# Hybrid attention and state-space layer with gated residual and layer norm

A Trainium2 kernel in raw Bass, and a series of changes to it. Each change is traced through the code, then its result is given.

Each engine runs its own program, and semaphores order them; `Chain.link` makes an engine wait for its own previous instruction. The tensor engine forms the fp32 products of the projections from three matmuls on high and low parts, which the scalar, Pool and vector engines split off. The output projection runs 32 steps `n` through a ring of four buffers, two halves of 16 steps, with four row tiles per half, each in two PSUM banks. For each of eight row tiles the vector engine applies gate and residual and takes statistics, the scalar engine computes the deviation and writes the normalised tile into one of four `yn` slots, and the vector engine and Pool apply gain and bias to the left and right columns. The sync engine stores each tile once `y_final` and `y_final_pool` count it, the last tile half by half.

## The inputs

The reference program's inputs, by name, type and shape:

~~~text
x: float32 [1, 1024, 1024]
c: float32 [1, 1024]
positions: int32 [1, 1024]
w_ada: float32 [1, 1024, 3072]
b_ada: float32 [1, 3072]
w_in: float32 [1, 1024, 4304]
q_norm_g: float32 [1, 384]
w_qb: float32 [1, 384, 1536]
kv_norm_g: float32 [1, 256]
w_kvb: float32 [1, 256, 2048]
conv_w: float32 [1, 4, 1536]
conv_b: float32 [1, 1536]
dt_bias: float32 [1, 16]
a_log: float32 [1, 16]
d_skip: float32 [1, 16]
ssm_norm_g: float32 [1, 1024]
w_out: float32 [1, 2048, 1024]
ln_g: float32 [1, 1024]
ln_b: float32 [1, 1024]
~~~

## The kernel

This version passes the check below. Parts that the changes do not touch are left out, as marked.

~~~python
from contextlib import ExitStack
import numpy as np
import concourse.bass as bass
from concourse import mybir
F32 = mybir.dt.float32
F32R = mybir.dt.float32r
I32 = mybir.dt.int32
ALU = mybir.AluOpType
ACT = mybir.ActivationFunctionType
AX = mybir.AxisListType
P = 128
D = 1024
S = 1024
KT = D // P
HB = 512
NHALF = S // HB
HEADS = 8
ROPE = 64
QW = 192
QLT = 3
KLT = 2
LAT = QLT + KLT
SSM_H = 16
NST = 8
CONVT = 12
TAPS = 4
CHUNKS = S // P
W_KV_ROPE = 640
W_ZATT = 704
W_XBC = 1728
W_DT = 3264
W_ZSSM = 3280
Z_ATT0 = 5
Z_SSM0 = 13
C_CONVW, C_CONVB, C_QG, C_KVG, C_SG, NVEC = 24, 72, 84, 87, 89, 97
ALPHA = 2.0 ** 0.25
RMS_EPS = 1e-6
LN_EPS = 1e-5
SCALE = 192.0 ** -0.5
NEG = -1.0e30
MAGIC = 12582912.0
# ... lines 42 to 44 left out
RT = 4
RING = 4
TURNED = (0, 1, 2, 3, 4, 6, 8, 10)
DT0, AC0 = 64, 96
B0 = 64
R_HI, R_LO, R_SEL, NROPEC = 4, 5, 6, 14
def build_layer(nc, x, c, pos, w_ada, b_ada, w_in, qg, w_qb, kvg, w_kvb, conv_w, conv_b, dt_bias,
                a_log, d_skip, ssmg, w_out, ln_g, ln_b, const_in, out):
    scr = nc.dram_tensor("proj_scratch", [21, P, S], F32).ap()
    scy = nc.dram_tensor("ssm_scratch", [NST, P, S], F32).ap()
    scg = nc.dram_tensor("ssm_gated_scratch", [NST, P, S], F32).ap()
    sco = nc.dram_tensor("attn_scratch", [HEADS, P, S], F32).ap()
    ctx = ExitStack()
    with ctx:
        def at(offset, spec):
            made = []
            for name, shape, dt in spec:
                made.append(nc.alloc_sbuf_tensor_at(name, shape, dt, offset=offset))
                offset += -(-int(np.prod(shape[1:])) * 4 // 32) * 32
            return made, offset
        def sem(name):
            return ctx.enter_context(nc.semaphore(name))
# ... lines 67 to 108 left out
        MX, OW = HB * 4, D * 4
# ... lines 110 to 119 left out
        bank = [ctx.enter_context(nc.psum_tensor(f"bank{i}", [P, 2, HB], F32)) for i in range(4)]
        def bk(i):
            return bank[i // 2][:, i % 2, :]
        FIRST = (2, 3, 0, 1, 4, 5, 6, 7, 8, 9)
        def unit_at(u, h):
            return FIRST.index(u) if isinstance(h, int) and h == 0 else u
        def unit_bank(u, h):
            if isinstance(h, int) and h == 0:
                return bk(4 + FIRST.index(u) % 4)
            return bk(6) if u in (1, 3) else bk(7)
        HW_PART = (slice(0, 768), slice(768, 1280))
# ... lines 131 to 228 left out
        ow_in = [sem(f"ow_in{q}") for q in range(RING)]
        gated_mixed = sem("gated_mixed")
        e_hi = sem("e_hi")
        e_split = sem("e_split")
        o_mm = sem("o_mm")
        bank_done = sem("bank_done")
        left_done = sem("left_done")
        res_ready = sem("res_ready")
        res_in = sem("res_in")
        ln_in = sem("ln_in")
        rs_ready = sem("rs_ready")
        norm_ready = sem("norm_ready")
        root_ln = sem("root_ln")
        stat_ready = sem("stat_ready")
        var_ready = sem("var_ready")
        gain_ready = sem("gain_ready")
        y_final = sem("y_final")
        y_final_pool = sem("y_final_pool")
        done = [sem(f"out_stored{q}") for q in range(RT)]
        block = ctx.enter_context(nc.Block())
        class Chain:
            def __init__(self, eng, s):
                self.eng, self.s, self.n, self.base = eng, s, 0, 0
            def link(self, ins):
                ins.then_inc(self.s, 1)
                self.n += 1
                self.eng.wait_ge(self.s, self.base + self.n)
            def loop(self, i, per):
                self.start, self.per = self.n, per
                self.base, self.n = self.start + per * i, 0
            def end(self, count):
                assert self.n == self.per, (self.n, self.per)
                self.base, self.n = 0, self.start + self.per * count
        RIGHT, LEFT = slice(HB, D), slice(0, HB)
        def dt_columns(w):
            return w[:, 0, :, ROPE:P].rearrange("p k (r h) -> p k r h", h=16)
        def u_low(eng, k):
            eng.wait_ge(uf_ready, k + 1)
            return eng.tensor_tensor(ul[:, k, :], uf[:, k % 2, :], uh[:, k, :].bitcast(F32), ALU.subtract)
        def rope_sum(eng, h):
            eng.wait_ge(qr_swapped, 32 * h + 32)
            eng.tensor_tensor(ta[:], ta[:], tb[:], ALU.add).then_inc(qr_sum, 1)
        def rope_low(eng, b, h):
            qr = hd[b][4]
            eng.wait_ge(qr_hi, h + 1)
            eng.tensor_tensor(qr[64:128, :], ta[64:128, :], qr[64:128, :].bitcast(F32),
                              ALU.subtract).then_inc(qr_ready, 1)
        w3 = w_in[0].rearrange("(k p) n -> p k n", p=P)
        @block.sync
        def _(sp):
# ... lines 279 to 289 left out
            def small_inputs():
                for dst, src in (
                    (gate_b[:], b_ada[0, 2 * D:3 * D].partition_broadcast(P)),
                    (dsr[:], d_skip[0].partition_broadcast(P)),
                    (rcst[:], const_in),
                    *[(dst[o:o + 16], src[0].rearrange("(h a) -> h a", a=1))
                      for dst, src in ((dtb, dt_bias), (alg, a_log)) for o in range(DT0, P, 16)],
                ):
                    sp.dma_start(dst, src).then_inc(small_in, 16)
# ... lines 299 to 314 left out
            def address(v):
                return v if isinstance(v, int) else sp.snap(v)
            def load_tile(p, col, wait):
                src = w3[:, :, bass.ds(address(col), P)]
                if wait is not None:
                    sp.wait_ge(w_split, wait)
                sp.dma_start(wraw[:, p], src).then_inc(w_in_sem[p], 16)
            def store_z(tile, p, i):
                dst = scr[bass.ds(address(i), 1)]
                sp.wait_ge(proj_evac, tile)
                sp.dma_start(dst, ost[:, p, :]).then_inc(z_out[p], 16)
            def store_y(i):
                col = address(i * P)
                sp.wait_ge(y_evac, 4 * i + 4)
                sp.dma_start(scy[:, :, bass.ds(col, P)].rearrange("j p l -> p j l"), xd[:]).then_inc(y_out, 16)
# ... lines 330 to 370 left out
            def latent(t):
                sp.wait_ge(w_split, 33 + t if t < 2 else 34)
                if t >= 2:
                    sp.wait_ge(lat_split, t - 1)
                sp.dma_start(wraw[:, t % 2], scr[t].rearrange("p (k n) -> p k n", n=P)).then_inc(lat_in[t % 2], 16)
# ... lines 376 to 391 left out
            def swap_q(h):
                sp.wait_ge(hp_evac, 2 if isinstance(h, int) and h == 0 else 10 * h + 4)
                sp.dma_start(tb[0:64], ta[64:128]).then_inc(qr_swapped, 16)
                sp.dma_start(tb[64:128], ta[0:64]).then_inc(qr_swapped, 16)
            swap_q(0)
            def mixed_and_weights(n):
                q, half, kt = n % RING, n // 16, n % 16
                if n >= RING:
                    sp.wait_ge(e_split, 2 * (n - RING) + 2)
                sp.dma_start(owr[q][:], w_out[0, kt * P:(kt + 1) * P, :]).then_inc(ow_in[q], 16)
                if kt == HEADS - 1:
                    sp.wait_ge(o_out, 16 * HEADS)
                src = sco[kt] if kt < HEADS else scg[kt - HEADS]
                sp.dma_start(mxr[q][:], src[:, half * HB:(half + 1) * HB]).then_inc(mx_in[q], 16)
# ... lines 406 to 428 left out
            def store_rows(s):
                sp.wait_ge(y_final, s + 1)
                sp.wait_ge(y_final_pool, s + 1)
                sp.dma_start(out[0, s * P:(s + 1) * P, :], yn[:, s % RT, :]).then_inc(done[s % RT], 16)
            head_weights(1, 1)
            head_io(0, True)
            with sp.Fori(1, HEADS - 2) as h:
                head_io(h, True)
            head_io(HEADS - 2, True)
            head_io(HEADS - 1, False)
            for n in range(4, 32):
                mixed_and_weights(n)
                if n == 8:
                    sp.wait_ge(pv_ready, 2 * HEADS)
                    sp.dma_start(res[:], x[0].rearrange("(s p) d -> p s d", p=P)).then_inc(res_in, 16)
                    sp.dma_start(lgb[:], ln_g[0].partition_broadcast(P)).then_inc(ln_in, 16)
                    sp.dma_start(lbb[:], ln_b[0].partition_broadcast(P)).then_inc(ln_in, 16)
                if 26 <= n < 30:
                    store_rows(n - 26)
            for s in range(RT, CHUNKS - 1):
                store_rows(s)
            for ready, r in ((y_final_pool, RIGHT), (y_final, LEFT)):
                sp.wait_ge(ready, CHUNKS)
                sp.dma_start(out[0, S - P:S, r], yn[:, RT - 1, r]).then_inc(done[RT - 1], 16)
            for q in range(RT):
                sp.wait_ge(done[q], 48 if q == RT - 1 else 32)
        @block.gpsimd
        def _(pool):
            ch = Chain(pool, poolc)
            ch.link(pool.memset(ident[:], 0.0))
            pool.affine_select(ident[:], ident[:], pattern=[[-1, P]], compare_op=ALU.not_equal, fill=1.0,
                               base=0, channel_multiplier=1).then_inc(consts, 1)
            ch.link(pool.memset(mask_qk[:], 0.0))
            pool.affine_select(mask_qk[:], mask_qk[:], pattern=[[-1, P]], compare_op=ALU.is_ge, fill=NEG,
                               base=0, channel_multiplier=1).then_inc(consts, 1)
            ch.link(pool.memset(mask_ls[:], 0.0))
            pool.affine_select(mask_ls[:], mask_ls[:], pattern=[[1, P]], compare_op=ALU.is_ge, fill=NEG,
                               base=0, channel_multiplier=-1).then_inc(consts, 1)
            pool.memset(ones[:], 1.0).then_inc(consts, 1)
            def split_tile(p, tile):
                pool.wait_ge(w_hi, tile + 1)
                pool.tensor_tensor(wl[:, p], wraw[:, p], wh[:, p].bitcast(F32), ALU.subtract).then_inc(w_split, 1)
            pool.wait_ge(w_hi, 1)
            pool.tensor_tensor(wl[:, 0, :, 0:ROPE], wraw[:, 0, :, 0:ROPE], wh[:, 0, :, 0:ROPE].bitcast(F32), ALU.subtract)
            pool.tensor_tensor(dt_columns(wl), wraw[:, 0, :, ROPE:ROPE + 16].unsqueeze(2).to_broadcast([P, KT, 4, 16]),
                               dt_columns(wh).bitcast(F32), ALU.subtract).then_inc(w_split, 1)
            split_tile(1, 1)
            for k in range(KT - 2):
# ... lines 477 to 486 left out
            with pool.Fori(0, CHUNKS) as i:
# ... lines 488 to 492 left out
                split_tile(1, 2 * i + 19)
            def weights_low(h, part):
                r = HW_PART[part]
                pool.wait_ge(hw_hi, 2 * h + part + 1)
                pool.tensor_tensor(hwl[:, r], hwr[:, r], hwh[:, r].bitcast(F32), ALU.subtract).then_inc(hw_split, 1)
            for t in range(LAT):
                if t == 2:
# ... lines 500 to 503 left out
                pool.tensor_tensor(lo, wraw[:, t % 2].rearrange("p k n -> p (k n)"), hi.bitcast(F32),
                                   ALU.subtract).then_inc(lat_split, 1)
            def ssm_tile(h, g):
                pool.wait_ge(y_in, 16 * h + 16)
                pool.wait_ge(zy_in, 16 * h + 16)
                pool.tensor_tensor(rl[:, 1, :], rl[:, 1, :], rl[:, 0, :], ALU.mult).then_inc(yg_ready, 1)
                pool.wait_ge(yg_ready, h + 1)
                ch.link(pool.tensor_tensor(rl[:, 0, :], rl[:, 1, :], rl[:, 1, :], ALU.mult))
                pool.tensor_tensor(sqa[:, g, :], sqa[:, g, :], rl[:, 0, :], ALU.add).then_inc(sqa_ready, 1)
            def rope_query(b, h):
                rope_sum(pool, h)
                rope_low(pool, b, h)
                pool.wait_ge(qr_ready, h + 1)
            def gain_right(s):
                pool.wait_ge(norm_ready, s + 1)
                v = yn[:, s % RT, RIGHT]
                ch.link(pool.tensor_tensor(v, v, lgb[:, RIGHT], ALU.mult))
                pool.tensor_tensor(v, v, lbb[:, RIGHT], ALU.add).then_inc(y_final_pool, 1)
            def beside_head(h, b):
                weights_low(h + 1, 1)
                ssm_tile(h, 0 if not isinstance(h, int) else h // 4)
                rope_query(1 - b, h + 1)
                if not (isinstance(h, int) and h == HEADS - 2):
                    weights_low(h + 2, 0)
            weights_low(1, 0)
            pool.wait_ge(y_evac, 4 * CHUNKS)
            ch.link(pool.memset(sqa[:], 0.0))
            ch.loop(0, 2)
            with pool.Fori(0, 2) as pair:
                ch.base, ch.n = ch.start + 2 * pair, 0
                for b in range(2):
                    beside_head(2 * pair + b, b)
            ch.end(2)
            for h in range(4, 7):
                beside_head(h, h % 2)
            ssm_tile(7, 1)
            pool.wait_ge(ln_in, 32)
            for s in range(CHUNKS - 1):
                gain_right(s)
            pool.wait_ge(gain_ready, 1)
            v = yn[:, RT - 1, RIGHT]
            pool.tensor_tensor(v, v, lbb[:, RIGHT], ALU.add).then_inc(y_final_pool, 1)
        @block.tensor
        def _(pe):
            def three(dst, ah, al, bh, bl, start, stop):
                pe.matmul(dst, ah, bh, start=start, stop=False)
                pe.matmul(dst, ah, bl, start=False, stop=False)
                return pe.matmul(dst, al, bh, start=False, stop=stop)
            pe.wait_ge(consts, 4)
            def modulation(k):
                pe.wait_ge(ada_acc, k + 1)
                for part in range(2):
                    mm = pe.matmul(bk(6)[:, 2 * k + part:2 * k + part + 1], acc[:, k % 2, part * P:(part + 1) * P],
                                   ones[:, 0:1], start=True, stop=True)
                mm.then_inc(mod_mm, 1)
            def x_transposes(k):
                pe.wait_ge(x_in[k], 16)
                if k >= 1:
                    pe.wait_ge(uf_ready, k)
                for s in range(CHUNKS):
                    m = pe.transpose(bk(4 + s // 4)[:, (s % 4) * P:(s % 4 + 1) * P],
                                     xin[:, s, k * P:(k + 1) * P], ident[:])
                m.then_inc(xt_ready, 1)
            def proj_mm(p, n, k, start, stop):
                r = slice(n * HB, (n + 1) * HB)
                return three(bk(2 * p + n), wh[:, p, k, :], wl[:, p, k, :],
                             uh[:, k, r], ul[:, k, r], start, stop)
# ... lines 571 to 589 left out
            def proj_tile(p, tile):
                pe.wait_ge(w_split, tile + 1)
                for n in range(NHALF):
                    pe.wait_ge(proj_evac, 2 * tile + n - 3)
                    for k in range(KT):
                        mm = proj_mm(p, n, k, k == 0, k == KT - 1)
                    mm.then_inc(proj_ready, 1)
# ... lines 597 to 612 left out
            with pe.Fori(4, 9) as j:
                for p in range(2):
                    proj_tile(p, 2 * j + p)
            def proj_part(p, n, part, tile):
                if part == 0:
                    if n == 0:
# ... lines 619 to 657 left out
                def fill(count):
                    for _ in range(count):
                        p, n, part = next(parts)
                        proj_part(p, n, part, 2 * c + 18 + p)
# ... lines 662 to 757 left out
            def values(g, b, h, fill):
                vh, vl = hd[b][5:]
                if g == 0:
                    pe.wait_ge(hp_evac, 10 * h + (14 if fill else 10))
                pe.wait_ge(pt_split, 12 * h + (4, 12)[g])
                if not (isinstance(h, int) and h == 0 and g == 0):
# ... lines 764 to 770 left out
            def gated_sum(u):
                if u == 0:
                    pe.wait_ge(sqa_ready, HEADS)
                    pe.wait_ge(hp_evac, 10 * HEADS)
                else:
                    pe.wait_ge(sr_copied, u)
                pe.matmul(bk(7), ones[:], sqa[:, u // 2, (u % 2) * HB:(u % 2 + 1) * HB], start=True,
                          stop=True).then_inc(sr_mm, 1)
            def out_rows(n, s, cols=(0, 1)):
                q, half, kt = n % RING, n // 16, n % 16
                if s == 0:
                    pe.wait_ge(e_split, 2 * n + 2)
                if n == 0:
                    for ready, value in (((exp_done, 63),), ((exp_done, 64),), ((pt_split, 96),),
                                         ((o_ready, 16), (sr_copied, 4)))[s]:
                        pe.wait_ge(ready, value)
                if n == 16:
                    pe.wait_ge(res_ready, s + 1)
                rows = slice(s * P, (s + 1) * P)
                for col in cols:
                    c = slice(col * HB, (col + 1) * HB)
                    mm = three(bk(2 * s + col), mxh[q][:, rows], mxl[q][:, rows], owh[q][:, c], owl[q][:, c],
                               kt == 0, kt == 15)
                if cols == (0,):
                    if kt == 15:
                        mm.then_inc(left_done, 1)
                elif kt == 15:
                    mm.then_inc(bank_done, 1)
                elif s == RT - 1:
                    mm.then_inc(o_mm, 1)
# ... lines 801 to 835 left out
            gated_sum(0)
            out_rows(0, 2)
            gated_sum(1)
            out_rows(1, 2)
            gated_sum(2)
            out_rows(2, 2)
            gated_sum(3)
            out_rows(0, 3)
            out_rows(1, 3)
            out_rows(3, 2)
            out_rows(2, 3)
            out_rows(3, 3)
            for n in range(RING, 28):
                for s in range(RT):
                    out_rows(n, s)
            for s, cols in ((0, (0, 1)), (1, (0, 1)), (2, (0, 1)), (3, (0,)), (3, (1,))):
                for n in range(28, 32):
                    out_rows(n, s, cols)
        @block.scalar
        def _(act):
            ch = Chain(act, actc)
            act.wait_ge(w_in_sem[0], 32)
            act.activation(wh[:, 0, :, 0:ROPE], wraw[:, 0, :, 0:ROPE], ACT.Copy)
            act.activation(dt_columns(wh), wraw[:, 0, :, ROPE:ROPE + 16].unsqueeze(2).to_broadcast([P, KT, 4, 16]),
                           ACT.Copy).then_inc(w_hi, 1)
            act.wait_ge(w_in_sem[1], 16)
            act.activation(wh[:, 1], wraw[:, 1], ACT.Copy).then_inc(w_hi, 1)
            act.wait_ge(colv_ready, 1)
            for k in range(KT):
                act.wait_ge(mod_mm, k + 1)
                for part in range(2):
                    j = 8 * part + k
                    m = act.activation(modc[:, j:j + 1], bk(6)[:, 2 * k + part:2 * k + part + 1], ACT.Identity,
                                       bias=colv[:, j:j + 1])
# ... lines 870 to 877 left out
            def high(p, arrived, tile):
                act.wait_ge(w_in_sem[p], arrived)
                if not isinstance(tile, int) or tile >= 2:
                    act.wait_ge(proj_ready, 2 * tile - 2)
                act.activation(wh[:, p], wraw[:, p], ACT.Copy).then_inc(w_hi, 1)
            def evac(tile, p, dst):
                for n in range(NHALF):
                    act.wait_ge(proj_ready, 2 * tile + n + 1)
                    act.activation(dst[:, n * HB:(n + 1) * HB], bk(2 * p + n), ACT.Copy).then_inc(proj_evac, 1)
# ... lines 887 to 889 left out
            for n in range(NHALF):
                r = slice(n * HB, (n + 1) * HB)
                act.wait_ge(proj_ready, 4 * 0 + 1 + n)
                act.activation(dtv[DT0:P, r], bk(n)[DT0:P], ACT.Identity,
                               bias=dtb[DT0:P]).then_inc(dt_v, 1)
                act.activation(ost[0:ROPE, 0, r], bk(n)[0:ROPE], ACT.Copy).then_inc(proj_evac, 1)
            evac(1, 1, qk[:, 0, :])
            act.activation(small[DT0:P, 0:1], alg[DT0:P], ACT.Exp)
            act.wait_ge(dt_abs, 1)
            ch.link(act.activation(dtw[DT0:P], dtw[DT0:P], ACT.Exp))
            act.activation(dtw[DT0:P], dtw[DT0:P], ACT.Ln, bias=1.0).then_inc(dt_log, 1)
            for t in range(2, 6):
                evac(t, t % 2, qk[:, t - 1, :])
# ... lines 903 to 913 left out
            def conv_tile(j, p, free, before):
                if free:
                    act.wait_ge(conv_done, j - 1)
                evac(j + 6, p, xr[:, p, 3:3 + S])
                high(p, 16 * (j // 2 + 5) + (16 if p == 0 else 0), j + 8)
                if before is not None:
                    act.wait_ge(conv_done, j)
                    act.activation(cx[:, before, :], cx[:, before, :], ACT.Silu).then_inc(silu_done, 1)
# ... lines 922 to 924 left out
            for g in range(2):
                act.activation(rb[:, g, :], bank[2 + g][:].rearrange("p a b -> p (a b)"), ACT.Sqrt,
                               bias=rcst[:, 3:4], scale=1.0 / (384, 256)[g]).then_inc(root_ready, 1)
            with act.Fori(1, 6) as j2:
                for p in range(2):
# ... lines 930 to 938 left out
            def z_half(i, p, n):
                act.wait_ge(proj_ready, 4 * i + 36 + 2 * p + n + 1)
                if n == 0:
                    act.wait_ge(z_out[p], 16 * i + 16)
                act.activation(ost[:, p, n * HB:(n + 1) * HB], bk(2 * p + n), ACT.Silu).then_inc(proj_evac, 1)
            def exp_rows(r, c):
                act.wait_ge(acb_ready, 4 * c + r + 1)
                act.activation(exa[:, r % 2, :], bk(4 + r % 2), ACT.Exp).then_inc(exa_ready, 1)
            def exp_decay(r, c):
                act.wait_ge(arg_ready, 4 * c + r + 1)
                act.activation(dec[:, r % 2, :], dec[:, r % 2, :], ACT.Exp).then_inc(dec_ready, 1)
            def chunk(c, more):
# ... lines 951 to 981 left out
                if more:
                    high(1, 16 * c + 176, 2 * c + 21)
            def weights_high(h, part):
                r = HW_PART[part]
                if part == 0:
                    act.wait_ge(hw_in, 64 * h + 64)
                if not isinstance(h, int) or h > 0:
                    act.wait_ge(hp_ready, 10 * h - (6, 2)[part])
                act.activation(hwh[:, r], hwr[:, r], ACT.Copy).then_inc(hw_hi, 1)
            def latent_high(t):
                hi = qlh[:, t, :] if t < QLT else ckh[:, t - QLT, :]
                act.wait_ge(lat_in[t % 2], 16 * (t // 2 + 1))
                act.activation(hi, wraw[:, t % 2].rearrange("p k n -> p (k n)"), ACT.Copy).then_inc(lat_hi, 1)
# ... lines 995 to 1014 left out
            def qr_high(b, h):
                act.wait_ge(qr_sum, h + 1)
                act.activation(hd[b][4][:], ta[:], ACT.Copy).then_inc(qr_hi, 1)
            def probs(i, b, h):
                act.wait_ge(s_max, 8 * h + i + 1)
                if not (isinstance(h, int) and h == 0 and i < 2):
                    act.wait_ge(pt_ready, 12 * h + (-2, 0, 1, 2, 3, 4, 6, 8)[i])
                n = (i + 1) * P
                act.activation(prob[:, i % 2, 0:n], bank[i % 2][:].rearrange("p a b -> p (a b)")[:, 0:n], ACT.Exp,
                               bias=small[:, 8 + i % 2:9 + i % 2], scale=SCALE,
                               accum_out=small[:, 12 + i % 2:13 + i % 2]).then_inc(exp_done, 1)
            def turned_high(i, h):
                for t0 in range(0, i + 1, 4):
# ... lines 1028 to 1037 left out
            def gated_copy(u):
                act.wait_ge(sr_mm, u + 1)
                act.activation(rs[:, u // 2, (u % 2) * HB:(u % 2 + 1) * HB], bk(7), ACT.Identity, bias=rcst[:, 3:4],
                               scale=1.0 / HB).then_inc(sr_copied, 1)
            def out_high(n):
                q = n % RING
                if n == 0:
                    act.wait_ge(hp_ready, 10 * HEADS)
                if n == 3:
                    act.wait_ge(pv_ready, 2 * HEADS - 2)
                if n >= RING:
                    m = n - RING
                    if m % 16 == 15:
                        act.wait_ge(bank_done, RT)
                    else:
                        act.wait_ge(o_mm, m - m // 16 + 1)
                act.wait_ge(ow_in[q], 16 * (n // RING + 1))
                act.activation(owh[q][:], owr[q][:], ACT.Copy).then_inc(e_hi, 1)
                act.wait_ge(mx_in[q], 16 * (n // RING + 1))
                if n % 16 >= HEADS:
                    act.wait_ge(mx_norm, 8 * (n // 16) + n % 16 - 7)
                act.activation(mxh[q][:], mxr[q][:], ACT.Copy).then_inc(e_hi, 1)
            def head(h, b, fill, more=True):
                for i in range(8):
# ... lines 1062 to 1088 left out
            head(0, 0, True)
            with act.Fori(0, 2) as hp:
                head(2 * hp + 1, 1, True)
                head(2 * hp + 2, 0, True)
            head(5, 1, True)
            head(6, 0, True, False)
            head(7, 1, False)
            for u in range(4):
                gated_copy(u)
            def gated_root():
                act.wait_ge(sr_inverse, 4)
                act.activation(rs[:].rearrange("p g s -> p (g s)"), rs[:].rearrange("p g s -> p (g s)"), ACT.Sqrt
                               ).then_inc(rs_ready, 1)
            def deviation(s):
                act.wait_ge(stat_ready, s + 1)
                act.activation(bns[:, s, 16:17], bns[:, s, 13:14], ACT.Sqrt, bias=small[:, 20:21]).then_inc(root_ln, 1)
            def centred(s):
                act.wait_ge(var_ready, s + 1)
                if s >= RT:
                    act.wait_ge(done[s % RT], 16)
                for r in ((slice(0, D),) if s < CHUNKS - 1 else (RIGHT, LEFT)):
                    act.activation(yn[:, s % RT, r], res[:, s, r], ACT.Identity, bias=bns[:, s, 18:19],
                                   scale=bns[:, s, 17:18]).then_inc(norm_ready, 1)
            for n in range(4, 32):
                out_high(n)
                if n == 7:
                    gated_root()
                if 20 <= n < 24:
                    deviation(n - 20)
                if 21 <= n < 25:
                    centred(n - 21)
            for s in range(RT, CHUNKS):
                deviation(s)
                centred(s)
        @block.vector
        def _(dve):
            ch = Chain(dve, dvec)
            dve.memset(small[:, 20:21], LN_EPS)
            dve.wait_ge(c_in, 16)
            def scaled_sum(dst, w):
                ch.link(dve.tensor_scalar(dst, w(0), ccol[:, 0:1], None, ALU.mult))
                for t in range(1, KT):
                    ins = dve.scalar_tensor_tensor(dst, w(t), ccol[:, t:t + 1], dst, ALU.mult, ALU.add)
                    if t < KT - 1:
                        ch.link(ins)
                return ins
            for k in range(KT):
                dve.wait_ge(ada_in[k % 4], 32 * (k // 4 + 1))
                if k >= 2:
                    dve.wait_ge(mod_mm, k - 1)
                scaled_sum(acc[:, k % 2, :], lambda t, k=k: wada[:, k % 4, t, :]).then_inc(ada_acc, 1)
                if k == 0:
                    dve.wait_ge(colv_mm, 1)
                    ch.link(dve.tensor_copy(colv[:], bk(7)[:, 0:NVEC]))
                    dve.tensor_scalar(colv[:, 8:16], colv[:, 8:16], 1.0, None, ALU.add).then_inc(colv_ready, 1)
            for k in (KT - 2, KT - 1):
                u_low(dve, k).then_inc(u_split_last, 1)
            dve.wait_ge(w_hi, 3)
            dve.wait_ge(w_split, 2)
            dve.tensor_tensor(wl[:, 0], wraw[:, 0], wh[:, 0].bitcast(F32), ALU.subtract).then_inc(w_split, 1)
            ch.link(dve.memset(cx[:, 12, :], 0.0))
            dve.wait_ge(small_in, 16 * 11)
# ... lines 1151 to 1159 left out
            for k in range(CHUNKS):
                r = slice(k * P, (k + 1) * P)
                dve.tensor_tensor_scan(cx[AC0:AC0 + 16, 12, r], ones[d16, 0:P], dtv[d16, r], 0.0, ALU.mult, ALU.add)
                dve.tensor_tensor_scan(twice[:, r], ones[AC0:P, 0:P], dtv[AC0:P, r], 0.0, ALU.mult,
                                       ALU.add).then_inc(dt_done, 1)
            dve.wait_ge(dt_done, CHUNKS)
            ch.link(dve.tensor_copy(ach[rows], twice))
# ... lines 1167 to 1187 left out
            dve.wait_ge(kr_swapped, 32)
            dve.tensor_tensor(ropex, ropex, ropes, ALU.add).then_inc(kr_sum, 1)
            dve.wait_ge(krh_ready, 1)
            dve.tensor_tensor(krl[:], ropex, krh[:].bitcast(F32), ALU.subtract).then_inc(kr_ready, 1)
            dve.wait_ge(kr_ready, 1)
            dve.wait_ge(gate_mm, 1)
# ... lines 1194 to 1201 left out
            ch.link(dve.tensor_tensor(sqs, qk[:, 4, :], qk[:, 4, :], ALU.mult))
            dve.tensor_tensor(rb[:, 1, :], rb[:, 1, :], sqs, ALU.add).then_inc(sq_ready, 1)
            for p in range(2):
                ch.link(dve.memset(xr[:, p, 0:3], 0.0))
            def conv(j, p, taps, bias, dst):
                dve.wait_ge(proj_evac, 2 * j + 14)
                ch.link(dve.tensor_scalar(dst, xr[:, p, 3:3 + S], taps(3), bias, ALU.mult, ALU.add))
                for k in (2, 1):
                    ch.link(dve.scalar_tensor_tensor(dst, xr[:, p, k:k + S], taps(k), dst, ALU.mult, ALU.add))
                dve.scalar_tensor_tensor(dst, xr[:, p, 0:S], taps(0), dst, ALU.mult, ALU.add).then_inc(conv_done, 1)
            for j in range(2):
                conv(j, j, lambda k, j=j: colv[:, C_CONVW + 12 * k + j:C_CONVW + 12 * k + j + 1],
# ... lines 1214 to 1234 left out
            def ssd_round(r, c):
# ... lines 1236 to 1241 left out
                dve.tensor_tensor(cdv[:, 1, 4 * r:4 * r + 4], bk(4 + r % 2)[:, P - 1:HB:P],
                                  bdt[:, AC0 - DT0 + 4 * r:AC0 - DT0 + 4 * r + 4], ALU.subtract).then_inc(arg_ready, 1)
                dve.tensor_copy(cdv[:, 0, 4 * r:4 * r + 4], exa[:, r % 2, P - 1:HB:P])
                if r >= 2:
# ... lines 1246 to 1253 left out
            def y_out_round(r, c):
                dve.wait_ge(y_ready, 4 * c + r + 1)
                if r == 0:
                    dve.wait_ge(xd_ready, c + 1)
                v = bk(6 + r % 2)[:, 0:2 * P].rearrange("p (j l) -> p j l", j=2)
                dve.tensor_tensor(xd[:, 2 * r:2 * r + 2, :], v, xd[:, 2 * r:2 * r + 2, :], ALU.add).then_inc(y_evac, 1)
# ... lines 1260 to 1300 left out
            def lo_part(u, b, h):
# ... lines 1302 to 1307 left out
                if u < 2:
                    dve.tensor_tensor(qnl[:, r], unit_bank(u, h), qnh[:, r].bitcast(F32), ALU.subtract).then_inc(hp_evac, 1)
                elif u < 4:
                    dve.wait_ge(hp_ready, 10 * h + unit_at(u, h) + 1)
# ... lines 1312 to 1314 left out
                elif u < 6:
                    dve.tensor_tensor(knl[:, r], unit_bank(u, h), knh[:, r].bitcast(F32), ALU.subtract).then_inc(hp_evac, 1)
                elif u >= 8:
                    t = 4 * (u - 8)
                    dve.tensor_tensor(vl[:, t:t + 4, :], unit_bank(u, h).rearrange("p (t v) -> p t v", v=P),
                                      vh[:, t:t + 4, :].bitcast(F32), ALU.subtract).then_inc(hp_evac, 1)
            def row_max(i, h):
                dve.wait_ge(s_ready, 8 * h + i + 1)
                v = bank[i % 2][:].rearrange("p a b -> p (a b)")
                ch.link(dve.tensor_tensor(v[:, i * P:(i + 1) * P], v[:, i * P:(i + 1) * P], mask_qk[:], ALU.add))
                ch.link(dve.tensor_reduce(small[:, 4 + i % 2:5 + i % 2], v[:, 0:(i + 1) * P], AX.X, ALU.max))
                if not (isinstance(h, int) and h == 0 and i < 2):
                    dve.wait_ge(exp_done, 8 * h + i - 1)
                dve.tensor_scalar(small[:, 8 + i % 2:9 + i % 2], small[:, 4 + i % 2:5 + i % 2], -SCALE, None,
                                  ALU.mult).then_inc(s_max, 1)
            def normalise(i, h):
                dve.wait_ge(exp_done, 8 * h + i + 1)
                ch.link(dve.reciprocal(small[:, 16 + i % 2:17 + i % 2], small[:, 12 + i % 2:13 + i % 2]))
                n = (i + 1) * P
                dve.tensor_scalar(prob[:, i % 2, 0:n], prob[:, i % 2, 0:n], small[:, 16 + i % 2:17 + i % 2], None,
                                  ALU.mult).then_inc(p_ready, 1)
            def turned_low(i, h):
                for t0 in range(0, i + 1, 4):
                    n = TURNED[i] + t0 // 4
                    w = min(i + 1, t0 + 4) - t0
                    dve.wait_ge(pt_hi, 12 * h + n + 1)
                    q = slice((i % 4) * P, (i % 4 + 1) * P)
                    dve.tensor_tensor(ptl[:, t0:t0 + w, q], bk(4 + n % 2)[:, 0:w * P].rearrange("p (t q) -> p t q", q=P),
                                      pth[:, t0:t0 + w, q].bitcast(F32), ALU.subtract).then_inc(pt_split, 1)
            def gate_out(g, h):
                dve.wait_ge(pv_ready, 2 * h + g + 1)
                if g == 0:
                    dve.wait_ge(z_in, 16 * h + 16)
                    if not isinstance(h, int) or h > 0:
                        dve.wait_ge(o_out, 16 * h)
                r = slice(g * HB, (g + 1) * HB)
                dve.tensor_tensor(ob[:, r], bk(6), zs[:, r], ALU.mult).then_inc(o_ready, 1)
            def gated_inverse(u):
                dve.wait_ge(sr_copied, u + 1)
                v = rs[:, u // 2, (u % 2) * HB:(u % 2 + 1) * HB]
                dve.reciprocal(v, v).then_inc(sr_inverse, 1)
            def out_low(n):
                q, half, kt = n % RING, n // 16, n % 16
                if kt >= HEADS:
                    j = kt - HEADS
                    if n == HEADS:
                        dve.wait_ge(rs_ready, 1)
                    dve.wait_ge(mx_in[q], 16 * (n // RING + 1))
                    dve.scalar_tensor_tensor(mxr[q][:], mxr[q][:], colv[:, C_SG + j:C_SG + j + 1],
                                             rs[:, j // 4, half * HB:(half + 1) * HB], ALU.mult,
                                             ALU.mult).then_inc(mx_norm, 1)
                dve.wait_ge(e_hi, 2 * n + 1)
                dve.tensor_tensor(owl[q][:], owr[q][:], owh[q][:].bitcast(F32), ALU.subtract).then_inc(e_split, 1)
                dve.wait_ge(e_hi, 2 * n + 2)
                dve.tensor_tensor(mxl[q][:], mxr[q][:], mxh[q][:].bitcast(F32), ALU.subtract).then_inc(e_split, 1)
            def head(h, b, fill):
                normalise(0, h)
# ... lines 1372 to 1406 left out
            head(7, 1, False)
            def gated(s, r=slice(0, D)):
                return dve.tensor_tensor(gm[:, s % RT, r], bank[s % RT][:].rearrange("p a b -> p (a b)")[:, r],
                                         gate_b[:, r], ALU.mult)
            def residual(s, r=slice(0, D)):
                return dve.scalar_tensor_tensor(res[:, s, r], res[:, s, r], ALPHA, gm[:, s % RT, r], ALU.mult, ALU.add)
            def half_statistics(s, half):
                ch.link(dve.bn_stats(bns[:, s, 6 * half:6 * half + 6], res[:, s, (LEFT, RIGHT)[half]]))
            def statistics(s):
                dve.bn_aggr(bns[:, s, 12:14], bns[:, s, 0:12]).then_inc(stat_ready, 1)
            def scales(s):
                dve.wait_ge(root_ln, s + 1)
                ch.link(dve.reciprocal(bns[:, s, 17:18], bns[:, s, 16:17]))
                dve.scalar_tensor_tensor(bns[:, s, 18:19], bns[:, s, 12:13], -1.0, bns[:, s, 17:18], ALU.mult,
                                         ALU.mult).then_inc(var_ready, 1)
            def gain(s):
                v = yn[:, s % RT, LEFT]
                if s < CHUNKS - 1:
                    dve.wait_ge(norm_ready, s + 1)
                else:
                    w = yn[:, s % RT, RIGHT]
                    dve.wait_ge(norm_ready, CHUNKS)
                    dve.tensor_tensor(w, w, lgb[:, RIGHT], ALU.mult).then_inc(gain_ready, 1)
                    dve.wait_ge(norm_ready, CHUNKS + 1)
                ch.link(dve.tensor_tensor(v, v, lgb[:, LEFT], ALU.mult))
                dve.tensor_tensor(v, v, lbb[:, LEFT], ALU.add).then_inc(y_final, 1)
            for n in range(4, 32):
                if n < 8:
                    gated_inverse(n - 4)
                out_low(n)
                if n == 18:
                    dve.wait_ge(gate_ready, 1)
                    for s in range(RT):
                        dve.wait_ge(bank_done, s + 1)
                        gated(s).then_inc(res_ready, 1)
                    dve.wait_ge(res_in, 16)
                    dve.wait_ge(res_ready, RT)
                    for s in range(RT):
                        residual(s).then_inc(gated_mixed, 1)
                    dve.wait_ge(gated_mixed, RT)
                    dve.wait_ge(ln_in, 32)
                if 20 <= n < 24:
                    half_statistics(n - 20, 0)
                    half_statistics(n - 20, 1)
                    statistics(n - 20)
                if 21 <= n < 25:
                    scales(n - 21)
                if 22 <= n < 26:
                    gain(n - 22)
            for s in range(RT, CHUNKS):
                if s < CHUNKS - 1:
                    dve.wait_ge(bank_done, s + 1)
                    ch.link(gated(s))
                    ch.link(residual(s))
                    half_statistics(s, 0)
                    half_statistics(s, 1)
                else:
                    dve.wait_ge(left_done, 1)
                    ch.link(gated(s, LEFT))
                    ch.link(residual(s, LEFT))
                    half_statistics(s, 0)
                    dve.wait_ge(bank_done, s + 1)
                    ch.link(gated(s, RIGHT))
                    ch.link(residual(s, RIGHT))
                    half_statistics(s, 1)
                statistics(s)
                if RT < s < CHUNKS - 1:
                    gain(s - 1)
                scales(s)
            gain(CHUNKS - 2)
            gain(CHUNKS - 1)
_INS = ["x", "c", "positions", "w_ada", "b_ada", "w_in", "q_norm_g", "w_qb", "kv_norm_g", "w_kvb", "conv_w", "conv_b",
        "dt_bias", "a_log", "d_skip", "ssm_norm_g", "w_out", "ln_g", "ln_b"]
def constants():
    half = ROPE // 2
    inv = (np.float32(1.0) / np.power(np.float32(10000.0), np.arange(half, dtype=np.float32) / np.float32(half))).astype(np.float32)
    phase = np.repeat([np.pi / 2, np.pi / 2, np.pi, 0.0], half)
    t = np.zeros((P, NROPEC), np.float32)
    t[:, 0], t[:, 1], t[:, 2], t[:, 3] = np.tile(inv, 4), phase, phase / (2 * np.pi), RMS_EPS
    t[0:16, R_HI], t[16:32, R_HI], t[16:32, R_LO] = 1.0, -1.0, 1.0
    for j in range(8):
        for block in range(2):
            head = 2 * j + block
            t[[32 * block + head, 32 * block + 16 + head], R_SEL + j] = 1.0
    return t
def kernel(**inputs):
# ... lines 1493 to 1496 left out
    for name in _INS:
        a = np.ascontiguousarray(inputs[name])
        arrays[f"in_{name}"] = a
        args.append(nc.dram_tensor(f"in_{name}", a.shape, mybir.dt.from_np(a.dtype), kind="ExternalInput").ap())
    arrays["in_constants"] = constants()
    args.append(nc.dram_tensor("in_constants", [P, NROPEC], F32, kind="ExternalInput").ap())
    args.append(nc.dram_tensor("out_0", [1, S, D], F32, kind="ExternalOutput").ap())
# ... lines 1504 to 1507 left out
~~~

## The check

Each version is built for the chip and then run in the instruction-level simulator with its race detector on. The run must end, and the outputs must be finite and agree with the reference within bounds. A version can fail by a data race (a PSUM bank conflict among them), a semaphore race, a deadlock, NaN or inf, wrong values, a read of memory that it has not written, or a refusal by the build. The simulator fills memory that was never written with NaN and refuses most reads of bytes that still belong to an earlier tile.

## Change 1, to the kernel above

~~~diff
--- before.py
+++ after.py
@@ -241,7 +241,7 @@
         root_ln = sem("root_ln")
         stat_ready = sem("stat_ready")
         var_ready = sem("var_ready")
-        gain_ready = sem("gain_ready")
+        y_last = sem("y_last")
         y_final = sem("y_final")
         y_final_pool = sem("y_final_pool")
         done = [sem(f"out_stored{q}") for q in range(RT)]
@@ -447,8 +447,8 @@
                     store_rows(n - 26)
             for s in range(RT, CHUNKS - 1):
                 store_rows(s)
-            for ready, r in ((y_final_pool, RIGHT), (y_final, LEFT)):
-                sp.wait_ge(ready, CHUNKS)
+            for k, r in enumerate((LEFT, RIGHT)):
+                sp.wait_ge(y_last, k + 1)
                 sp.dma_start(out[0, S - P:S, r], yn[:, RT - 1, r]).then_inc(done[RT - 1], 16)
             for q in range(RT):
                 sp.wait_ge(done[q], 48 if q == RT - 1 else 32)
@@ -540,9 +540,6 @@
             pool.wait_ge(ln_in, 32)
             for s in range(CHUNKS - 1):
                 gain_right(s)
-            pool.wait_ge(gain_ready, 1)
-            v = yn[:, RT - 1, RIGHT]
-            pool.tensor_tensor(v, v, lbb[:, RIGHT], ALU.add).then_inc(y_final_pool, 1)
         @block.tensor
         def _(pe):
             def three(dst, ah, al, bh, bl, start, stop):
@@ -1101,14 +1098,14 @@
                                ).then_inc(rs_ready, 1)
             def deviation(s):
                 act.wait_ge(stat_ready, s + 1)
-                act.activation(bns[:, s, 16:17], bns[:, s, 13:14], ACT.Sqrt, bias=small[:, 20:21]).then_inc(root_ln, 1)
+                v = 19 if s == CHUNKS - 1 else 13
+                act.activation(bns[:, s, v + 3:v + 4], bns[:, s, v:v + 1], ACT.Sqrt, bias=small[:, 20:21]).then_inc(root_ln, 1)
             def centred(s):
                 act.wait_ge(var_ready, s + 1)
                 if s >= RT:
                     act.wait_ge(done[s % RT], 16)
-                for r in ((slice(0, D),) if s < CHUNKS - 1 else (RIGHT, LEFT)):
-                    act.activation(yn[:, s % RT, r], res[:, s, r], ACT.Identity, bias=bns[:, s, 18:19],
-                                   scale=bns[:, s, 17:18]).then_inc(norm_ready, 1)
+                act.activation(yn[:, s % RT, :], res[:, s, :], ACT.Identity, bias=bns[:, s, 18:19],
+                               scale=bns[:, s, 17:18]).then_inc(norm_ready, 1)
             for n in range(4, 32):
                 out_high(n)
                 if n == 7:
@@ -1119,7 +1116,8 @@
                     centred(n - 21)
             for s in range(RT, CHUNKS):
                 deviation(s)
-                centred(s)
+                if s < CHUNKS - 1:
+                    centred(s)
         @block.vector
         def _(dve):
             ch = Chain(dve, dvec)
@@ -1421,15 +1419,27 @@
                                          ALU.mult).then_inc(var_ready, 1)
             def gain(s):
                 v = yn[:, s % RT, LEFT]
-                if s < CHUNKS - 1:
-                    dve.wait_ge(norm_ready, s + 1)
-                else:
-                    w = yn[:, s % RT, RIGHT]
-                    dve.wait_ge(norm_ready, CHUNKS)
-                    dve.tensor_tensor(w, w, lgb[:, RIGHT], ALU.mult).then_inc(gain_ready, 1)
-                    dve.wait_ge(norm_ready, CHUNKS + 1)
+                dve.wait_ge(norm_ready, s + 1)
                 ch.link(dve.tensor_tensor(v, v, lgb[:, LEFT], ALU.mult))
                 dve.tensor_tensor(v, v, lbb[:, LEFT], ALU.add).then_inc(y_final, 1)
+            def last_tile(s):
+                for k, (ready, value, r) in enumerate(((left_done, 1, LEFT), (bank_done, s + 1, RIGHT))):
+                    dve.wait_ge(ready, value)
+                    ch.link(gated(s, r))
+                    ch.link(residual(s, r))
+                    ch.link(dve.bn_stats(bns[:, s, 6 * k:6 * k + 6], res[:, s, r]))
+                    if k == 0:
+                        gain(s - 1)
+                dve.bn_aggr(bns[:, s, 18:20], bns[:, s, 0:12]).then_inc(stat_ready, 1)
+                dve.wait_ge(stat_ready, s + 1)
+                dve.wait_ge(done[s % RT], 16)
+                for r in (LEFT, RIGHT):
+                    v = yn[:, s % RT, r]
+                    ch.link(dve.scalar_tensor_tensor(v, res[:, s, r], bns[:, s, 18:19], lgb[:, r], ALU.subtract, ALU.mult))
+                    if r == LEFT:
+                        dve.wait_ge(root_ln, s + 1)
+                        ch.link(dve.reciprocal(bns[:, s, 23:24], bns[:, s, 22:23]))
+                    dve.scalar_tensor_tensor(v, v, bns[:, s, 23:24], lbb[:, r], ALU.mult, ALU.add).then_inc(y_last, 1)
             for n in range(4, 32):
                 if n < 8:
                     gated_inverse(n - 4)
~~~

The change adds `last_tile`, which finishes the last row tile on the vector engine, drops that tile's `centred` and Pool steps, and gates its two stores on a new semaphore, `y_last`. Two things are to be checked: whether the vector program issues the instructions that raise `y_last` to 2, and whether every wait on `norm_ready` and read of `bns` for the last tile has a matching producer.

`.then_inc(y_last, 1)` stands only inside `last_tile`, once per half. The lines after its definition still run `for s in range(RT, CHUNKS)`, then `gain(CHUNKS - 2)` and `gain(CHUNKS - 1)`, and none of them calls `last_tile`. So `y_last` stays at 0 and neither half of the last tile can be stored.

For s = 7 the loop calls `statistics(s)`, whose `bn_aggr` fills columns 12:14 of `bns` and raises `stat_ready` to 8. That releases `deviation(7)`, which takes `v = 19` and reads column 19. The write of columns 18:20 is in the uncalled `last_tile`, and the statistics issued for tile 7 cover columns 0:14 only. The `Sqrt` therefore reads bytes of `bns` that the tile's statistics never filled.

`gain(7)` also needs `norm_ready` at 8, while `centred(0)` to `centred(6)` raise it to 7. That wait comes later: `scales(7)` stands before it and needs `root_ln` at 8, which this same `Sqrt` raises. The missing `y_last` shows only once every engine has stopped. The read is refused first.

Verdict: it reads memory that it has not written, or goes out of bounds.

Result: the version read memory that it had not written, or went out of bounds.

~~~text
RuntimeError: Attempt to read data for sbuf tensor bns_156 (id: 113) accessed memory that's potentially conflicting with
  - ptl_119 (line 62, 
~~~

## Change 2, to the kernel above

~~~diff
--- before.py
+++ after.py
@@ -1119,7 +1119,8 @@
                     centred(n - 21)
             for s in range(RT, CHUNKS):
                 deviation(s)
-                centred(s)
+                if s < CHUNKS - 1:
+                    centred(s)
         @block.vector
         def _(dve):
             ch = Chain(dve, dvec)
~~~

The change makes the scalar engine skip `centred` for the last row tile and leaves the other engines' programs as they are. Two things are to be checked: whether `norm_ready` reaches the values that `gain(CHUNKS - 1)` waits for, and whether `gain_ready`, `y_final` and `y_final_pool` reach the values that Pool and the last two stores need.

`.then_inc(norm_ready, 1)` stands in `centred`. The scalar engine calls it for tiles 0 to 3 in the `n` loop and, with the new condition, for 4, 5 and 6 afterwards. Each of these calls issues one activation, so `norm_ready` ends at 7. The two activations for tile 7, which would have brought it to 9, are not issued. `gain(CHUNKS - 1)` still takes its `else` branch and starts with `dve.wait_ge(norm_ready, CHUNKS)`, a wait for 8. The vector engine stops there.

The multiply behind that wait carries the only `.then_inc(gain_ready, 1)`, so `gain_ready` stays at 0. Pool, past `gain_right(6)`, holds at `pool.wait_ge(gain_ready, 1)` with `y_final_pool` at 7. The eighth `y_final` belongs to the end of `gain(7)`, so that count also stays at 7.

The sync engine asks `y_final_pool` for `CHUNKS`, which is 8, before storing the right half. It waits on Pool, Pool on the vector engine, and the vector engine on a scalar program that has no raise of `norm_ready` left. The kernel cannot end.

Verdict: it deadlocks.

Result: the version deadlocked.

~~~text
DeadlockException: Deadlock detected!
simulate(): machine quiescent with 9 timeline(s) still parked — deadlock:
  The program has branches, so an instruction said to be still to come may never run.
  Core 0: DVE is stuck at I-6865 (TensorTensor, kernel.py:1430): norm_ready (Sem228) is 7 and must be >= 8. Everything found on this core that adds to it has run; ACT I-5178 (Activation, kernel.py:1110) is the last in program order.
  Core 0: PE is stuck at I-6878 (EventSemaphore, just after kernel.py:551): barrier_Pool_Activation_PE_DVE_SP_release (Sem97) is 0 and must be >= 1. PL I-6885 (EventSemaphore) would add 4, but comes 4 instructions after I-900, where PL is stuck.
  Core 0: SP is stuck at I-623 (DMACopy, kernel.py:452): y_final_pool (Sem234) is 7 and must be >= 8. PL I-900 (TensorTensor, kernel.py:545) would add 1, but PL is stuck at it.
[cut]
~~~

## Change 3, to the kernel above

~~~diff
--- before.py
+++ after.py
@@ -1421,15 +1421,27 @@
                                          ALU.mult).then_inc(var_ready, 1)
             def gain(s):
                 v = yn[:, s % RT, LEFT]
-                if s < CHUNKS - 1:
-                    dve.wait_ge(norm_ready, s + 1)
-                else:
-                    w = yn[:, s % RT, RIGHT]
-                    dve.wait_ge(norm_ready, CHUNKS)
-                    dve.tensor_tensor(w, w, lgb[:, RIGHT], ALU.mult).then_inc(gain_ready, 1)
-                    dve.wait_ge(norm_ready, CHUNKS + 1)
+                dve.wait_ge(norm_ready, s + 1)
                 ch.link(dve.tensor_tensor(v, v, lgb[:, LEFT], ALU.mult))
                 dve.tensor_tensor(v, v, lbb[:, LEFT], ALU.add).then_inc(y_final, 1)
+            def last_tile(s):
+                for k, (ready, value, r) in enumerate(((left_done, 1, LEFT), (bank_done, s + 1, RIGHT))):
+                    dve.wait_ge(ready, value)
+                    ch.link(gated(s, r))
+                    ch.link(residual(s, r))
+                    ch.link(dve.bn_stats(bns[:, s, 6 * k:6 * k + 6], res[:, s, r]))
+                    if k == 0:
+                        gain(s - 1)
+                dve.bn_aggr(bns[:, s, 18:20], bns[:, s, 0:12]).then_inc(stat_ready, 1)
+                dve.wait_ge(stat_ready, s + 1)
+                dve.wait_ge(done[s % RT], 16)
+                for r, ready in ((LEFT, y_final), (RIGHT, y_final_pool)):
+                    v = yn[:, s % RT, r]
+                    ch.link(dve.scalar_tensor_tensor(v, res[:, s, r], bns[:, s, 18:19], lgb[:, r], ALU.subtract, ALU.mult))
+                    if r == LEFT:
+                        dve.wait_ge(root_ln, s + 1)
+                        ch.link(dve.reciprocal(bns[:, s, 23:24], bns[:, s, 22:23]))
+                    dve.scalar_tensor_tensor(v, v, bns[:, s, 23:24], lbb[:, r], ALU.mult, ALU.add).then_inc(ready, 1)
             for n in range(4, 32):
                 if n < 8:
                     gated_inverse(n - 4)
~~~

The change removes the last-tile branch from `gain` and defines `last_tile` on the vector engine, leaving the driving loop and the other engines' programs as they are. Two things are to be checked: whether some instruction still raises `gain_ready` for Pool's wait, and whether the `norm_ready` wait in `gain(CHUNKS - 1)` covers the scalar engine's write of the left half of `yn`.

`.then_inc(gain_ready, 1)` stood on the right-half multiply in the branch that the diff deletes from `gain`. Pool still runs `pool.wait_ge(gain_ready, 1)`. With that count at 0, Pool would stop with `y_final_pool` at 7 while the sync engine asks for 8. The new `last_tile` is called by no line.

For tile 7 the scalar engine still loops over `(RIGHT, LEFT)`. Tiles 0 to 6 leave `norm_ready` at 7, the right half raises it to 8, and the left half raises it to 9. `gain(CHUNKS - 1)` now runs `dve.wait_ge(norm_ready, s + 1)`, which is 8, and then multiplies `yn[:, s % RT, LEFT]` by `lgb`. Of tile 7, eight raises prove the right half only; the scalar engine's write of the left half is covered by the ninth.

The vector engine can thus read and write the left half while the activation is still producing it, and nothing orders the two. This data race comes before the hang: the read is issued as soon as the count is 8, while the starved `gain_ready` shows only once every engine has stopped.

Verdict: it fails with a data race.

Result: the version failed with a data race.

~~~text
RaceCondition: Single-core race (core 0)
READ(yn_155) without proper synchronization with prior op WRITE(yn_155) which is Activation instruction #568, but this READ is only synchronized with Activation instructions through #567.
Prior Instruction I-5184 : ACT Activation out=[dt.float32@yn_155_set+3072:[[4096, 128], [1, 512]]] in=[dt.float32@res_152_set+7168:[[8192, 128], [1, 512]], dt.float32@bns_156_set+186:[[192, 128], [1, 1]], dt.float32@bns_156_set+185:[[192, 128], [1, 1]], 0] func=ActivationFunctionType.Identity  update:S[norm_ready]++1
Current Instruction I-6869 : DVE TensorTensor wait:S[norm_ready]>=8 out=[dt.float32@yn_155_set+3072:[[4096, 128], [1, 512]]] in=[dt.float32@yn_155_set+3072:[[4096, 128], [1, 512]], dt.float32@lgb_153_set:[[1024, 128], [1, 512]]] op=AluOpType.mult  update:S[dve_chain]++1
~~~
